# A change to a kernel

A Trainium2 kernel in raw Bass. Each change is traced through the code before it is run; then its result is given, and at the end why.

## The inputs

From the reference program:

~~~python
D_MODEL = 1024
BATCH = 1
SEQ = 512
DEPTH = 2
DEC_BATCH = 1
DEC_SEQ = 32
PAST_LEN = 256
CHUNK = 64
HEAD_DIM = 64
H_A = 8
H_B = 4
H_C = 16
D_A = H_A * HEAD_DIM
D_B = H_B * 2 * HEAD_DIM
D_C = H_C * HEAD_DIM
IN_AB = 3 * D_A + 3 * D_B
IN_C = 3 * D_C + H_C
A_LEFT_CHUNKS = 8
A_PAST = A_LEFT_CHUNKS * CHUNK
A_BAND = A_PAST + CHUNK
REL_CLIP = 128
D_FF = 2816
N_SUB = 3
MACARON_W = 0.5
Q_BLOCK = 128
EPS = 1e-6
NEG_INF = -1e30
FORGET_BIAS_INIT = 3.0
ATTN_SCALE = HEAD_DIM ** -0.5
kernel_name = 'hybrid_chunk_stream_encoder_step'
_drawn_inputs = setup_inputs
def setup_inputs(seed: int = 0) -> dict:
    key = jax.random.key(seed)
    ks = jax.random.split(key, 32)
    n_even = (DEPTH + 1) // 2
    n_odd = DEPTH // 2
    a_win = min(A_PAST, PAST_LEN)
    def nrm(k, shape, s):
        return jax.random.normal(k, shape, jnp.float32) * s
    return {
        'x_prompt': nrm(ks[0], (BATCH, SEQ, D_MODEL), 1.0),
        'x_sample': nrm(ks[1], (DEC_BATCH, DEC_SEQ, D_MODEL), 1.0),
        'c_prompt': nrm(ks[2], (BATCH, D_MODEL), 1.0),
        'c_sample': nrm(ks[3], (DEC_BATCH, D_MODEL), 1.0),
        'cache_a_k': nrm(ks[4], (n_even, DEC_BATCH, a_win, H_A, HEAD_DIM), 1.0),
        'cache_a_v': nrm(ks[5], (n_even, DEC_BATCH, a_win, H_A, HEAD_DIM), 1.0),
        'cache_b_k': nrm(ks[6], (n_even, DEC_BATCH, PAST_LEN, H_B, 2 * HEAD_DIM), 1.0),
        'cache_b_v': nrm(ks[7], (n_even, DEC_BATCH, PAST_LEN, H_B, 2 * HEAD_DIM), 1.0),
        'cache_c_k': nrm(ks[8], (n_odd, DEC_BATCH, PAST_LEN, H_C, HEAD_DIM), 1.0),
        'cache_c_v': nrm(ks[9], (n_odd, DEC_BATCH, PAST_LEN, H_C, HEAD_DIM), 1.0),
        'cache_c_logf': jax.nn.log_sigmoid(FORGET_BIAS_INIT + nrm(ks[10], (n_odd, DEC_BATCH, PAST_LEN, H_C), 1.0)),
        'w_ada': nrm(ks[11], (DEPTH, D_MODEL, 3 * N_SUB * D_MODEL), 0.1 * D_MODEL ** -0.5),
        'b_ada': nrm(ks[12], (DEPTH, 3 * N_SUB * D_MODEL), 0.02),
        'norm_pre': 1.0 + nrm(ks[13], (DEPTH, N_SUB, D_MODEL), 0.05),
        'norm_post': 1.0 + nrm(ks[14], (DEPTH, N_SUB, D_MODEL), 0.05),
        'ffn_w_gate': nrm(ks[15], (DEPTH, 2, D_MODEL, D_FF), D_MODEL ** -0.5),
        'ffn_w_up': nrm(ks[16], (DEPTH, 2, D_MODEL, D_FF), D_MODEL ** -0.5),
        'ffn_w_down': nrm(ks[17], (DEPTH, 2, D_FF, D_MODEL), D_FF ** -0.5),
        'w_in_ab': nrm(ks[18], (n_even, D_MODEL, IN_AB), D_MODEL ** -0.5),
        'w_out_ab': nrm(ks[19], (n_even, D_A + D_B, D_MODEL), (D_A + D_B) ** -0.5),
        'relpos_a': nrm(ks[20], (n_even, H_A, 2 * REL_CLIP + 1), 0.2),
        'lambda_b': nrm(ks[21], (n_even, 4, HEAD_DIM), 0.1),
        'subln_b': 1.0 + nrm(ks[22], (n_even, 2 * HEAD_DIM), 0.05),
        'w_in_c': nrm(ks[23], (n_odd, D_MODEL, IN_C), D_MODEL ** -0.5),
        'b_f': FORGET_BIAS_INIT + nrm(ks[24], (n_odd, H_C), 0.5),
        'w_out_c': nrm(ks[25], (n_odd, D_C, D_MODEL), D_C ** -0.5),
    }
def setup_inputs(seed=0):
    import zlib
    import numpy as np
    out = dict(_drawn_inputs(seed))
    spreads = {}
    factors = {'relpos_a': 2.927}
    for name, (base, spread) in spreads.items():
        noise = np.random.default_rng([zlib.crc32(name.encode()), seed]).standard_normal(out[name].shape)
        drawn = base * np.exp(spread * noise) if base else spread * noise
        out[name] = __import__('jax').numpy.asarray(drawn.astype(out[name].dtype))
    for name, factor in factors.items():
        out[name] = (out[name] * factor).astype(out[name].dtype)
    return out
~~~

## The kernel

This version passes the check below. Parts that the changes do not touch are left out, as marked.

~~~python
from contextlib import ExitStack
import numpy as np
import concourse.bass as bass
from concourse import mybir
F32 = mybir.dt.float32
F32R = mybir.dt.float32r
I32 = mybir.dt.int32
ALU = mybir.AluOpType
ACT = mybir.ActivationFunctionType
AX = mybir.AxisListType
P = 128
DM = 1024
KT = DM // P
SEQ, DEC, PAST = 512, 32, 256
TOK = SEQ + DEC
HALF = TOK // 2
# ... lines 17 to 20 left out
D_FF = 2816
FT = D_FF // P
HD = 64
REL = 128
NSUB = 6
# ... lines 26 to 29 left out
NRAW, NREG = 4, 3
KIND = ["ffn", "ab", "ffn", "ffn", "c", "ffn"]
JOB = 512
JOB_U = 4
JB = JOB // P
# ... lines 35 to 39 left out
HEAD = 3
# ... lines 41 to 44 left out
DCH = ((0, 8), (8, 7), (15, 7))
ONCE = {"ffn": 6, "ab": 2, "c": 2}
POOL_X = [(6, 7)] * 6
APART = {"ffn": (7,), "ab": (6, 7), "c": (6, 7)}
NORM_V = [(0, 1)] * 5 + [(0, 1, 2, 3)]
FL_DECAY = 15
STEPS = 14
LIN_STEPS = 12
# ... lines 53 to 64 stand in the diff
JOB_POS = {n: i for i, n in enumerate(JOB_ORDER)}
ITEMS = 2 * HEAD + FT - HEAD
def by_seven(j, f):
# ... lines 68 to 73 stand in the diff
    return sum(len(r) for q, r in SEVEN.items() if q < j) + f - SEVEN[j][0]
def ffn_index(j):
    return KIND[:j].count("ffn")
def piece_at(jobs, step):
    for first, n in jobs.items():
# ... lines 79 to 83 left out
class Plan:
# ... lines 85 to 89 left out
        self.hl_last = {}
# ... lines 91 to 94 left out
        self.count = {}
    def load(self, name, tiles, split=True, hl=None, behind=None):
# ... lines 97 to 118 left out
        self.hl_last[hl] = u["name"]
    def sums(self, j, f, v, a, b):
        g, u = self.units["g", j, f], self.units["u", j, f]
        for key, raw, hl in (("V", u, v), ("A", u, a), ("B", g, b)):
            w = dict(name=(key, j, f), slot=raw["slot"], landed=raw["landed"], behind=None, acc=None,
                     tiles=KT // 2 if key == "V" else KT)
# ... lines 125 to 145 left out
def head_slots(j):
# ... lines 147 to 151 left out
    last = [("d", j - 1, 7, c) for c in range(3)]
# ... lines 153 to 158 left out
def plan():
# ... lines 160 to 164 left out
    for j, kind in enumerate(KIND):
        apart = head_slots(j)
        if kind == "ffn":
# ... lines 168 to 172 left out
            for i, name in enumerate(seq):
                hl, behind = apart.get(name, (None, None))
                x, _, f = name
                if by_seven(j, f):
# ... lines 177 to 184 stand in the diff
                        s.load(name, KT, split=None)
                        s.sums(j, f, ("v", n % 2), a, b)
                        a, b, spare, other = b, a, other, spare
# ... lines 188 to 229 left out
def program(nc, ins, outs):
# ... lines 231 to 234 left out
    ws = plan()
# ... lines 236 to 264 left out
    with ExitStack() as ctx:
# ... lines 266 to 268 left out
        def sb_at(name, shape, dt, offset):
            return nc.alloc_sbuf_tensor_at(name, shape, dt, offset=offset)
        def size(shape):
            return int(np.prod(shape[1:])) * 4
# ... lines 273 to 281 left out
        h_hi = sb("h_hi", [P, KT, TOK], F32R)
        lo_at = cursor[0]
        h_lo = sb("h_lo", [P, KT, TOK], F32R)
# ... lines 285 to 290 left out
        sums = sb("sums", [P, 2, 3, HALF])
# ... lines 292 to 322 left out
        union = cursor[0]
# ... lines 324 to 327 left out
        slot_hi = {("r", i): w_hi[:, i] for i in range(NREG)}
        slot_lo = {("r", i): w_lo[:, i] for i in range(NREG)}
        def slots(kind, n, at, cols=P):
# ... lines 331 to 352 left out
        def w_all(s, tiles):
            return s if len(s.shape) == 4 else s[:, 0:tiles, :]
        def raw_all(u, s):
# ... lines 356 to 368 stand in the diff
        norm_rows = sb_at("norm_rows", [96, P], F32, rows_at + 512)
        ada_rows = sb_at("ada_rows", [72, 2, P], F32, rows_at + 1024)
        lam_in = sb_at("lam_in", [P, 4, HD], F32, rows_at + 2048)
        rel_in = sb_at("rel_in", [8, 257], F32, rows_at + 3072)
        rel_rev = sb_at("rel_rev", [8, 384], F32, rows_at + 3072 + 1056)
# ... lines 374 to 423 left out
        def half(a):
            return slice(a * HALF, (a + 1) * HALF)
# ... lines 426 to 447 left out
        unit_done = sem("unit_done")
# ... lines 449 to 466 left out
        gate_read = sem("gate_read")
        prod_done = sem("prod_done")
# ... lines 469 to 489 left out
        t_step = sem("t_step")
        t_hi_done = sem("t_hi_done")
        t_lo_done = sem("t_lo_done")
        w_summed = sem("w_summed")
        part_copied = sem("part_copied")
        gate_summed = sem("gate_summed")
        late_silu = sem("late_silu")
        up_summed = sem("up_summed")
# ... lines 498 to 500 left out
        job_coef = sem("job_coef")
# ... lines 502 to 571 left out
        class Stage:
            def __init__(self, kind, st):
# ... lines 574 to 578 left out
                first = 0 if kind == "ab" else 4
# ... lines 580 to 591 left out
        def stages(emit, kind, after_first=None):
# ... lines 593 to 685 left out
        def gu_items():
            return [(f, (a,)) for a in (0, 1) for f in range(HEAD)] + [(f, (0, 1)) for f in range(HEAD, FT)]
        items_gu = gu_items()
        def item_banks(i):
            f, halves = items_gu[i]
            if len(halves) == 2:
# ... lines 692 to 699 stand in the diff
            return work[:, (k // 2 + SEVEN[j][0]) % 2, half(k % 2)]
        def item_of(f):
            return HEAD + f
        def t_of(f):
            return {0: "P5", 1: "P6", 2: "P7", 3: "P4"}[(f - 6) // 4]
# ... lines 705 to 713 left out
        def _(sp):
# ... lines 715 to 722 left out
            def load(name, src, cols=P):
# ... lines 724 to 727 left out
                sp.dma_start(raw[:, u["slot"], 0:u["tiles"], 0:cols], src).then_inc(raw_in[u["slot"]], 16)
# ... lines 729 to 754 left out
            for j, kind in enumerate(KIND):
                if kind == "ffn":
# ... lines 757 to 766 left out
                    for m, c in down_units():
                        k0, tiles = DCH[c]
                        load(("d", j, m, c), down_d[j][m, :, k0:k0 + tiles, :])
                        load_ada()
                else:
                    if kind == "c":
                        load(("f", j), wfl_d, 16)
                    for st in range(8):
                        t = st // 2 if kind == "ab" else st
                        first = 12 * (st % 2) + t if kind == "ab" else t
# ... lines 777 to 804 left out
        def _(pool):
# ... lines 806 to 824 left out
            def cross(j, m, a):
# ... lines 826 to 835 left out
                product = nc.gpsimd.tensor_tensor(xy[:, half(n % 2)], xs, ys, ALU.mult)
# ... lines 837 to 892 left out
            def kv(st):
                if st.st < 8:
# ... lines 895 to 915 left out
                    settle(pool)
# ... lines 917 to 934 stand in the diff
                        last_end(j)
                    continue
                pool.wait_ge(unit_done, ws.after(("d", j - 1, 7, 2)))
                if kind == "ab":
                    nc.gpsimd.iota(dist_i[:], pattern=[[-1, SEQ]], base=SEQ - P, channel_multiplier=1)\
# ... lines 940 to 949 left out
        def _(pe):
            steps = [0]
            def out_part(j, m, k):
# ... lines 953 to 960 left out
                if k == KT - 1:
                    i.then_inc(unit_done, 1)
                    steps[0] += 1
                    assert ws.count[u["name"], 0] == steps[0], u["name"]
            def chunk(name, halves, out, hi, lo, k0=0, first=True, last=True, gradual=None, mid=None):
# ... lines 966 to 969 left out
                for k in range(u["tiles"]):
# ... lines 971 to 978 left out
                                                 stop=last and k == u["tiles"] - 1 and n == 2)
                m.then_inc(unit_done, 1)
# ... lines 981 to 1093 left out
            def head_bank(j, kind, a, i, name):
                if kind == "ffn":
                    item = HEAD * a + i // 2
                    up = name[0] == "u"
                    base = ITEMS * ffn_index(j)
                    b = item_banks(item)[int(up)][0]
                    if item >= 2:
                        pe.wait_ge(prod_done if up else gate_read, base + item - 1)
                    elif j > 0:
                        bank_free(j - 1, b)
                    elif up:
                        pe.wait_ge(job_coef, len(START))
# ... lines 1106 to 1131 left out
            def part_product(name, unit, kh, out, moving, begins, ready=None):
                u = U[unit]
                pe.wait_ge(lo_done, u["idx"] + 1)
                if ready is not None:
                    pe.wait_ge(*ready)
                w_h, w_l = slot_hi[u["hl"]], slot_lo[u["hl"]]
                hi, lo = moving
                for k in range(4):
                    for n, (w, mv) in enumerate(((w_h, hi), (w_h, lo), (w_l, hi))):
                        m = nc.tensor.matmul(out, w_tile(w, 4 * kh + k), mv[:, k, :], start=begins and k == 0 and n == 0,
                                             stop=k == 3 and n == 2, skip_group_check=not begins)
                m.then_inc(unit_done, 1)
                steps[0] += 1
# ... lines 1145 to 1167 stand in the diff
                for i in range(2 * HEAD, ITEMS):
                    f = items_gu[i][0]
                    if by_seven(j, f):
                        seven_products(j, f, i)
                        continue
                    for up, name in enumerate((("g", j, f), ("u", j, f))):
                        pe.wait_ge(prod_done if up else gate_read, base + i)
# ... lines 1175 to 1177 left out
            def project(j, kind):
                base = ITEMS * ffn_index(j)
                sums_behind = {f + 4: n for f, n in DN_JOBS[j].items()} if kind == "ffn" else {}
                groups_of = out_order(kind, j)
                for part, group in enumerate(groups_of):
                    for i, (name, halves) in enumerate(group):
# ... lines 1184 to 1188 left out
                        for a in halves:
                            if c == 0:
                                if m >= 2:
                                    pe.wait_ge(sq_done, last_before(j, m - 2, a) + 1)
# ... lines 1193 to 1206 stand in the diff
                            mid = {1: {3: lambda: spread(j, 0, 1)}}
                            if j + 1 < NSUB:
                                mid[2] = {3 if kind == "ffn" else 2: lambda: spread(j, 0, 2)}
# ... lines 1210 to 1212 left out
                        chunk(name, halves, out, *src, k0=DCH[c][0] if kind == "ffn" else 0, first=c == 0,
                              last=kind != "ffn" or c == len(DCH) - 1, mid=mid)
# ... lines 1215 to 1268 left out
            def stage(st):
# ... lines 1270 to 1290 left out
                def turn(i):
                    new, base = st.new, st.at("tr")
# ... lines 1293 to 1479 left out
            last = NSUB - 1
            for n, (src, a, t) in enumerate(nat_turns):
                if n == 0:
                    pe.wait_ge(y_done, last_before(last, 6, 1) + 1)
                elif n == 1:
                    pe.wait_ge(y_norm_v, y_norms(last, 0, KT - 1)[1])
# ... lines 1486 to 1491 left out
                if n == 3:
                    pe.wait_ge(y_done, last_before(last, 7, 1) + 1)
# ... lines 1494 to 1498 left out
        def _(act):
            def split(name):
                u = U[name]
                act.wait_ge(raw_in[u["slot"]], u["landed"])
                if u["hl_prev"] is not None:
                    act.wait_ge(unit_done, ws.after(u["hl_prev"]))
                if u["behind"] is not None:
                    act.wait_ge(unit_done, ws.count[u["behind"]])
                if name[0] in "AB":
                    act.wait_ge(w_summed, 4 * pair_number(*name[1:]) + (2 if name[0] == "A" else 4))
                dst = slot_hi[u["hl"]]
                src = raw[:, u["slot"], 4:8, :] if name[0] == "V" else raw_all(u, dst)
                nc.scalar.activation(w_all(dst, u["tiles"]), src, ACT.Copy).then_inc(hi_done, 1)
            def half_split(u, part):
                if part == 0:
                    act.wait_ge(raw_in[u["slot"]], u["landed"])
                    if u["hl_prev"] is not None:
                        act.wait_ge(unit_done, ws.after(u["hl_prev"]))
# ... lines 1517 to 1519 left out
            def take(j, m, a):
                n = last_before(j, m, a)
                i = n - 2 * KT * j
# ... lines 1523 to 1530 stand in the diff
                    q, b = slot_before(j, a, m)
                    if q in APART[KIND[j]]:
                        act.wait_ge(mean_done, 2 + 2 * j + b + 1)
                    elif q > 0:
# ... lines 1535 to 1542 left out
                for g, c, h in cols:
                    k = nc.scalar.activation(y[:, m, c], src[:, h], ACT.Identity,
                                             scale=co_gate[:, gate_at(j), m, g:g + 1], bias=zero[:, 0:1])
# ... lines 1546 to 1557 left out
            def rstd_out(j, a):
                act.wait_ge(spread_done, rstd_at(j, a, 1))
                nc.scalar.activation(rstd[:, a, :], root_bank(j, a, 1), ACT.Copy).then_inc(rstd_done, 1)
            def hidden(j, a, tiles):
                for m in tiles:
                    act.wait_ge(pre_done, 2 * KT * j + KT * a + m + 1)
                    act.wait_ge(job_coef, JOB_POS[6 * j + m // JB] + 1)
                    for g, c in groups(a):
                        k = nc.scalar.activation(h_hi[:, m, c], pre[:, m, c], ACT.Identity,
                                                 bias=co_shift[:, j % 2, m, g:g + 1], scale=1.0)
                    k.then_inc(h_hi_done, 1)
            def gate(j, i):
# ... lines 1570 to 1576 stand in the diff
                nc.scalar.activation(hidden_work(i), gate_out(i, False), ACT.Silu).then_inc(gate_read, 1)
            def act_part(j, i):
                base = ITEMS * ffn_index(j)
                f, halves = items_gu[i]
                act.wait_ge(prod_done, base + i + 1)
                if j == 0 and f == 8:
                    act.wait_ge(rel_dram, 32)
# ... lines 1584 to 1637 stand in the diff
            def turned_x(n):
                a, t = nat_last[n]
# ... lines 1640 to 1643 left out
            def tail_ffn(j):
                take(j, 6, 0)
                if j + 1 == NSUB:
# ... lines 1647 to 1650 left out
                    act.wait_ge(unit_done, ws.count[("d", j, 7, 1), 1])
# ... lines 1652 to 1733 left out
            def head_ffn(j):
                if j == 0:
                    head_first()
                else:
# ... lines 1738 to 1746 left out
                    gate(j, 2)
                    act_part(j, 2)
# ... lines 1749 to 1759 stand in the diff
                    f = items_gu[i][0]
                    if by_seven(j, f):
                        seven_item(j, f, i)
# ... lines 1763 to 1773 stand in the diff
                    else:
                        split(("g", j, f + 1) if f + 1 < FT else ("d", j, 0, 0))
                    act_part(j, i)
            def project_mixer(j, kind):
                act.wait_ge(s_ps, off["c"]["s"] * (1 if kind == "ab" else 2))
                act.wait_ge(pv_done, off["c"]["pv"] + (40 if kind == "c" else 0))
                load_table(2 * j + 1, ACT.Sqrt)
# ... lines 1781 to 1786 left out
            def project_ffn(j):
                names = [("d", j, m, c) for m, c in down_units()]
                load_table(2 * j + 1, ACT.Sqrt)
# ... lines 1790 to 1796 stand in the diff
                        take(j, m, 0)
# ... lines 1798 to 1807 left out
            for m in range(KT):
                if m in X_ACT:
                    act.wait_ge(xt_ps, m + 1)
                    nc.scalar.activation(x[:, m, :], turned_x0(m), ACT.Copy).then_inc(x_copied_a, 1)
# ... lines 1812 to 1818 left out
            def rows_of(i):
                act.wait_ge(rows_ps, i + 1)
                nc.scalar.activation(start_rows(i), start_bank(i)[:, :], ACT.Copy).then_inc(rows_out, 1)
# ... lines 1822 to 1854 left out
            def stage(st):
                order, att = st.order, st.att
                plan_t = tr_plan(st)
                def evac(k, a=None):
# ... lines 1859 to 1862 left out
                    nc.scalar.activation(two(dst) if a is None else dst[:, half(a)], src, ACT.Copy,
                                         scale=HD ** -0.5 if k == 2 else 1.0).then_inc(kv_evac, 1)
# ... lines 1865 to 1960 left out
            def b_root(h0, h1):
# ... lines 1962 to 1964 left out
                nc.scalar.activation(heads, heads, ACT.Sqrt, scale=1.0 / P, bias=eps[:, 0:1]).then_inc(b_std, 1)
            def normed_hi(hd, src, src_dec):
                act.wait_ge(ot_ps, 2 * hd + 1)
                nc.scalar.activation(o_hi[:, 4 + hd, 0:SEQ], src, ACT.Copy).then_inc(o_hi_done, 1)
                act.wait_ge(ot_ps, 2 * hd + 2)
                nc.scalar.activation(o_hi[:, 4 + hd, SEQ:TOK], src_dec, ACT.Copy).then_inc(o_hi_done, 1)
            def empty_forget():
                for n, (dst, k) in enumerate(((lf_nat, 0), (dqT, 1))):
                    act.wait_ge(fl_ps, 2 + n)
                    nc.scalar.activation(dst[:, 0:QT, :], ps_s[:, k, 0:64].rearrange("p (t h) -> p t h", h=16),
                                         ACT.Copy).then_inc(fl_act, 1)
                    nc.scalar.activation(dst[0:DEC, QT, :], ps_s[0:DEC, k, 64:80], ACT.Copy).then_inc(fl_act, 1)
# ... lines 1977 to 1987 left out
        def _(dve):
            def split(name):
                u = U[name]
                dve.wait_ge(hi_done, u["idx"] + 1)
                w_h, w_l = slot_hi[u["hl"]], slot_lo[u["hl"]]
                src = raw[:, u["slot"], 4:8, :] if name[0] == "V" else raw_all(u, w_l)
                nc.vector.tensor_tensor(w_all(w_l, u["tiles"]), src,
                                        w_all(w_h, u["tiles"]).bitcast(F32), ALU.subtract).then_inc(lo_done, 1)
            def weight_sums(j, f):
# ... lines 1997 to 1999 left out
                dve.wait_ge(lo_done, U["V", j, f]["idx"] + 1)
# ... lines 2001 to 2005 left out
                dve.wait_ge(w_summed, done + 3)
# ... lines 2007 to 2062 stand in the diff
                    .then_inc(prod_done, 1)
            halves_split = [0]
# ... lines 2065 to 2080 left out
            def accumulate(n, k):
                u = U["ada", n, k]
                nth = JOB_POS[n] - len(START)
                if k == 0 and nth > 0:
                    dve.wait_ge(job_summed, JOB_POS[n])
# ... lines 2086 to 2102 left out
            def coefs(n):
                j, kind, tiles = coef_of(n)
# ... lines 2105 to 2109 left out
                dve.wait_ge(job_summed, JOB_POS[n] + 1)
# ... lines 2111 to 2116 left out
                if kind == 0:
                    nc.vector.tensor_tensor(co_shift[:, par, tiles, :], src, bias, ALU.add).then_inc(job_coef, 1)
# ... lines 2119 to 2121 left out
                if kind == 1:
                    nc.vector.scalar_tensor_tensor(co_scale[:, par, tiles, :], co_tmp[:], 1.0, gain, ALU.add, ALU.mult)\
                        .then_inc(job_coef, 1)
# ... lines 2125 to 2169 left out
            def scale(j, a, m):
# ... lines 2171 to 2209 left out
            def product(j, i):
                base = ITEMS * ffn_index(j)
                f, halves = items_gu[i]
                dve.wait_ge(gate_read, base + i + 1)
                dve.wait_ge(unit_done, ws.count[("u", j, f), halves[-1]])
                nc.vector.tensor_tensor(hidden_work(i), hidden_work(i), gate_out(i, True), ALU.mult).then_inc(prod_done, 1)
            def act_low(j, i):
                base = ITEMS * ffn_index(j)
                f, halves = items_gu[i]
                c = columns(halves)
                dve.wait_ge(act_hi_done, base + i + 1)
                dve.wait_ge(prod_done, base + i + 1)
                nc.vector.tensor_tensor(act_lo[:, f, c], work[:, f % 2, c], act_hi[:, f, c].bitcast(F32), ALU.subtract)\
                    .then_inc(act_lo_done, 1)
# ... lines 2224 to 2322 left out
            def head_ffn(j):
                if j == 0:
                    head_first()
                else:
# ... lines 2327 to 2349 left out
                    scale(j, 1, 7)
                    low(j, 1, 6)
                    low(j, 1, 7)
# ... lines 2353 to 2365 stand in the diff
                for i in range(2 * HEAD, ITEMS):
                    f = items_gu[i][0]
                    if by_seven(j, f):
                        seven_item(j, f, i)
                        continue
                    if f > HEAD:
                        split(("u", j, f))
# ... lines 2373 to 2382 stand in the diff
                        split(("V", j, f + 1))
                        weight_sums(j, f + 1)
# ... lines 2385 to 2390 stand in the diff
                    product(j, i)
                    if f + 1 == first_seven(j):
                        split(("B", j, f + 1))
                    act_low(j, i)
                    if f - 2 in GU_JOBS[j]:
                        coefs(GU_JOBS[j][f - 2])
            def project_ffn(j):
                names = [("d", j, m, c) for m, c in down_units()]
                held = None
# ... lines 2400 to 2406 stand in the diff
                        add_squares(j, held, 0)
                        add_squares(j, held, 1)
                        held = None
                    p = piece_at(DN_JOBS[j], i)
                    if p is not None:
                        accumulate(*p)
                    if c == 2 and 0 < m < 6:
                        if p is not None and p[1] == JOB_U - 1:
                            held = m
# ... lines 2416 to 2447 left out
            nc.vector.tensor_tensor(lam_p, lam_in[:, 0:4:2, :], lam_in[:, 1:4:2, :], ALU.mult).then_inc(lam_done, 1)
# ... lines 2449 to 2496 left out
            def stage(st):
                order, att = st.order, st.att
                lag = 3 if att == "b" else 2
                def add_bias(j):
# ... lines 2501 to 2508 left out
                    if att == "a":
# ... lines 2510 to 2514 left out
                        lo = 0 if t else P
# ... lines 2516 to 2699 left out
~~~

## The check

Each version is built for the chip and then run in the instruction-level simulator with its race detector on. The run must end, and the outputs must be finite and agree with the reference within bounds. A version can fail by a data race, a semaphore race, a deadlock, NaN or inf, wrong values, a read of memory that it has not written, or a refusal by the build. The simulator fills memory that was never written with NaN and refuses most reads of bytes that still belong to an earlier tile. The race detector takes semaphore waits and drains, with what follows from them, as order. Queue order serves between TensorE's matmuls and transposes, except in the row-tile case below; on another engine it does not order a compute instruction's write after an earlier compute instruction's read, whatever the distance. It also counts as data races, when nothing orders them, two engines on one PSUM bank and 32-partition quadrant, reads included; two matmuls from different row tiles of one tiling mode into one bank and quadrant; and two Pool instructions in which different Q7 cores both read or both write the same 16 partitions, the cores being counted from each operand's start partition. A wait on an engine's compute instruction covers its earlier compute instructions. Most reads of SBUF or PSUM bytes last written under another tensor's name are refused, padding included.

## Change 1, to the kernel above

~~~diff
--- before.py
+++ after.py
@@ -53,12 +53,12 @@
 SCORE_STEPS = {0: 2, 2: 2, 4: 4, 8: 2}
 TURN_STEPS = {"a": (4, 8, 12), "c": (4, 8, 12), "b": (5, 9, 13), None: (4, 8, 12)}
 GU_JOBS = {0: {f: 4 + i for i, f in enumerate((4, 6, 8, 10, 12, 14, 16, 18))},
-           2: {f: 16 + i for i, f in enumerate((4, 7, 10, 13, 16, 19))},
-           3: {f: 25 + i for i, f in enumerate((4, 6, 8, 10, 12, 14, 16, 18))},
+           2: {f: 16 + i for i, f in enumerate((11, 13, 15, 17, 19))},
+           3: {f: 25 + i for i, f in enumerate((9, 11, 13, 15, 17, 19))},
            5: {}}
-DN_JOBS = {0: {4 * i: 12 + i for i in range(4)}, 2: {5 * i: 22 + i for i in range(3)},
-           3: {5 * i: 33 + i for i in range(3)}, 5: {}}
-SEVEN = {5: range(5, FT)}
+DN_JOBS = {0: {4 * i: 12 + i for i in range(4)}, 2: {4 * i: 21 + i for i in range(4)},
+           3: {4 * i: 31 + i for i in range(4)}, 5: {4: 35}}
+SEVEN = {2: range(5, 11), 3: range(5, 9), 5: range(5, FT)}
 LATE = (range(12, 17), range(17, FT), ())
 PARTS = ("P1", "P5", "P6", "P3", "P7", "P2", "P4")
 JOB_ORDER = list(START) + list(range(4, NJOB))
@@ -68,6 +68,10 @@
     return f in SEVEN.get(j, ())
 def first_seven(j):
     return SEVEN[j][0] if j in SEVEN else None
+def held_back(j):
+    return j in SEVEN and SEVEN[j].stop == FT
+def seven_before(j):
+    return len([q for q in SEVEN if q < j])
 def gate_at(j):
     return 2 if j == NSUB - 1 else j % 2
 def pair_number(j, f):
@@ -177,8 +181,9 @@
                     n = f - SEVEN[j][0]
                     if n == 0 and x == "g":
                         spare, a, b = (("r", (s.regular + k) % NREG) for k in range(3))
-                        s.hl_last["b", 0] = ("u", j, f - 1)
-                        other = ("b", 0)
+                        other = ("b", 0) if held_back(j) else ("b", 1)
+                        if held_back(j):
+                            s.hl_last[other] = ("u", j, f - 1)
                     if x == "g":
                         s.load(name, KT, hl=spare)
                     else:
@@ -356,13 +361,18 @@
             r = raw[:, u["slot"], 0:u["tiles"], 0:s.shape[-1]]
             return r.rearrange("p (f h) n -> p f h n", h=2) if len(s.shape) == 4 else r
         act_f = sb_at("act_f", [P, FT, TOK], F32, union + size([1, FT, TOK]))
-        t_at = union + size([1, 6, TOK])
-        t_hi, t_lo, t_f = {}, {}, {}
-        for k in range(4):
-            at = t_at + k * size([1, 4, TOK])
-            t_hi[k + 1] = sb_at(f"t_hi{k}", [P, 4, HALF], F32R, at)
-            t_lo[k + 1] = sb_at(f"t_lo{k}", [P, 4, HALF], F32R, at + size([1, 2, TOK]))
-            t_f[k + 1] = sb_at(f"t_f{k}", [P, 4, HALF], F32, at + size([1, 2, TOK]))
+        t_hi, t_lo, t_f = ({j: {} for j in SEVEN} for _ in range(3))
+        for held, tiles in ((True, (6, 10, 14, 18)), (False, (14, 18, FT + 14, FT + 18))):
+            for k, tile in enumerate(tiles):
+                at = union + size([1, tile, TOK])
+                hi = sb_at(f"t_hi{tile}_{held}", [P, 4, HALF], F32R, at)
+                lo = sb_at(f"t_lo{tile}_{held}", [P, 4, HALF], F32R, at + size([1, 2, TOK]))
+                whole = sb_at(f"t_f{tile}_{held}", [P, 4, HALF], F32, at + size([1, 2, TOK]))
+                for j in SEVEN:
+                    if held_back(j) == held:
+                        t_hi[j][k + 1], t_lo[j][k + 1], t_f[j][k + 1] = hi, lo, whole
+        slot_hi["b", 1], slot_lo["b", 1] = (sb_at(f"b_slot{t}", [P, KT, P], F32R, union + size([1, t, TOK]))
+                                            for t in (12, FT + 12))
         x_nat = sb_at("x_nat", [P, QT + 1, DM], F32, union)
         rows_at = union + size([1, QT + 1, DM])
         c_rows = sb_at("c_rows", [16, P], F32, rows_at)
@@ -692,8 +702,8 @@
                 return (0, 1), (2, 3)
             return (i % 2,) * 2, (2 + i % 2,) * 2
         T_ORDER = (3, 1, 2, 4)
-        def seven_banks(f):
-            if (FT - f) % 2 == 0:
+        def seven_banks(j, f):
+            if (SEVEN[j].stop - f) % 2 == 0:
                 return bank(0), bank(1), ps_s[:, 0, 0:HALF]
             return bank(2), bank(3), ps_s[:, 1, 0:HALF]
         def kept(j, k):
@@ -917,18 +927,11 @@
                     for src, (dp, ds) in zip((k_nat, v_nat), kv_out[n]):
                         pool.dma_start(dp[st.tile_of(0)], src[:, st.new, 0:QT, :]).then_inc(kv_stored[st.new], 16)
                         pool.dma_start(ds[st.tile_of(0)], src[0:DEC, st.new, QT, :]).then_inc(kv_stored[st.new], 16)
-            def up_sums(j):
-                for f in SEVEN[j]:
-                    n = pair_number(j, f)
-                    pool.wait_ge(part_copied, 4 * n + 4)
-                    nc.gpsimd.tensor_tensor(kept(j, 3), kept(j, 3), kept(j, 2), ALU.add).then_inc(up_summed, 1)
             dec_rows = dec_scratch.rearrange("h (o n) -> h o n", o=1)
             pool.wait_ge(rel_done, 2)
             pool.dma_start(rel_rows[:, :], rel_rev[:]).then_inc(rel_dram, 16)
             for j, kind in enumerate(KIND):
                 if kind == "ffn":
-                    if j in SEVEN:
-                        up_sums(j)
                     if j + 1 < NSUB:
                         ffn_end(j)
                     else:
@@ -1145,23 +1148,26 @@
                 assert ws.count[name, 1] == steps[0], (name, steps[0])
             def seven_products(j, f, i):
                 n, base = pair_number(j, f), ITEMS * ffn_index(j)
-                x_bank, z_bank, w_bank = seven_banks(f)
+                x_bank, z_bank, w_bank = seven_banks(j, f)
                 def of_h(tiles, a):
                     return h_hi[:, tiles, half(a)], h_lo[:, tiles, half(a)]
                 def of_t(k):
-                    return t_hi[k], t_lo[k]
+                    return t_hi[j][k], t_lo[j][k]
                 first, second = slice(0, 4), slice(4, 8)
                 if f == SEVEN[j][0]:
-                    pe.wait_ge(t_lo_done, 4 * (n // len(SEVEN[j]) + 1))
-                    pe.wait_ge(prod_done, base + i)
+                    pe.wait_ge(t_lo_done, 4 * seven_before(j) + 4)
+                    if (SEVEN[j].stop - f) % 2:
+                        pe.wait_ge(prod_done, base + i)
+                    else:
+                        pe.wait_ge(gate_read, base + i)
                 pe.wait_ge(prod_done, base + i - 1)
                 part_product(("P1", j, f), ("g", j, f), 0, x_bank, of_h(first, 0), True)
                 part_product(("P5", j, f), ("A", j, f), 1, z_bank, of_t(1), True)
-                part_product(("P6", j, f), ("B", j, f), 0, x_bank, of_t(2), False, (part_copied, 4 * n + 1))
-                part_product(("P3", j, f), ("B", j, f), 1, z_bank, of_h(second, 1), False, (part_copied, 4 * n + 2))
-                part_product(("P7", j, f), ("A", j, f), 0, x_bank, of_t(3), False, (part_copied, 4 * n + 3))
+                part_product(("P6", j, f), ("B", j, f), 0, x_bank, of_t(2), False, (part_copied, 3 * n + 1))
+                part_product(("P3", j, f), ("B", j, f), 1, z_bank, of_h(second, 1), False, (part_copied, 3 * n + 2))
+                part_product(("P7", j, f), ("A", j, f), 0, x_bank, of_t(3), False, (part_copied, 3 * n + 3))
                 part_product(("P2", j, f), ("g", j, f), 1, w_bank, of_h(second, 0), True)
-                part_product(("P4", j, f), ("V", j, f), 0, x_bank, of_t(4), False, (part_copied, 4 * n + 4))
+                part_product(("P4", j, f), ("V", j, f), 0, x_bank, of_t(4), False, (up_summed, n + 1))
             def gate_up(j):
                 base = ITEMS * ffn_index(j)
                 sums_at = {f + 2: n for f, n in GU_JOBS[j].items()}
@@ -1193,14 +1199,14 @@
                                     pe.wait_ge(y_done, last_before(j, m - 2, a) + 1)
                                 elif kind == "ffn":
                                     pe.wait_ge(prod_done if m else gate_read, base + ITEMS)
-                                    if j in SEVEN:
+                                    if held_back(j):
                                         pe.wait_ge(prod_done, base + ITEMS - 1)
-                        if kind == "ffn" and m == 0 and j not in SEVEN:
+                        if kind == "ffn" and m == 0 and not held_back(j):
                             pe.wait_ge(act_lo_done, base + HEAD + sum(DCH[c]))
                         out = {a: bank(2 * (m % 2) + a) for a in halves}
                         src = (act_hi, act_lo) if kind == "ffn" else (o_hi, o_lo)
                         mid = None
-                        if kind == "ffn" and m == 0 and j in SEVEN:
+                        if kind == "ffn" and m == 0 and held_back(j):
                             mid = {k: lambda at=base + item_of(DCH[c][0] + k) + 1: pe.wait_ge(act_lo_done, at)
                                    for k in range(DCH[c][1])}
                         if part == 2:
@@ -1523,8 +1529,9 @@
                 act.wait_ge(unit_done, ws.count[item_unit(j, m), a])
                 src = bank(2 * (m % 2) + a)
                 gated = j + 1 < NSUB
+                if m % JB == 0:
+                    act.wait_ge(job_coef, JOB_POS[6 * j + 4 + m // JB] + 1)
                 if m == 0:
-                    act.wait_ge(job_coef, JOB_POS[6 * j + 5] + 1)
                     act.wait_ge(mean_done, 2 + 2 * j)
                     dst = sums[:, a, 0:2, :]
                 else:
@@ -1570,7 +1577,9 @@
                 base = ITEMS * ffn_index(j)
                 f, halves = items_gu[i]
                 act.wait_ge(unit_done, ws.count[("g", j, f), halves[-1]])
-                if i >= 2:
+                if by_seven(j, f - 1):
+                    act.wait_ge(prod_done, base + i)
+                elif i >= 2:
                     act.wait_ge(act_lo_done, base + i - 1)
                 elif j > 0:
                     act.wait_ge(mean_done, 2 + 2 * j)
@@ -1584,54 +1593,56 @@
                 nc.scalar.activation(act_hi[:, f, columns(halves)], work[:, f % 2, columns(halves)], ACT.Copy)\
                     .then_inc(act_hi_done, 1)
             def block_highs(j, ks):
-                n = len([q for q in SEVEN if q < j])
                 for k in ks:
-                    act.wait_ge(t_step, 8 * n + {3: 3, 1: 5, 2: 6, 4: 8}[k])
-                    nc.scalar.activation(t_hi[k][:], t_f[k][:], ACT.Copy, scale=-1.0 if k < 3 else 1.0)\
+                    act.wait_ge(t_step, 8 * seven_before(j) + {3: 3, 1: 5, 2: 6, 4: 8}[k])
+                    nc.scalar.activation(t_hi[j][k][:], t_f[j][k][:], ACT.Copy, scale=-1.0 if k < 3 else 1.0)\
                         .then_inc(t_hi_done, 1)
             def late_high(j, f):
                 act.wait_ge(prod_done, ITEMS * ffn_index(j) + item_of(f) + 1)
-                if f >= 6:
+                if held_back(j) and f >= 6:
                     act.wait_ge(unit_done, ws.count[(t_of(f), j, FT - 1), 1])
                 nc.scalar.activation(act_hi[:, f, :], act_f[:, f, :], ACT.Copy).then_inc(act_hi_done, 1)
             def seven_item(j, f, i):
                 n, base = pair_number(j, f), ITEMS * ffn_index(j)
-                x_bank, z_bank, _ = seven_banks(f)
-                first, last = f == SEVEN[j][0], f == FT - 1
+                x_bank, z_bank, _ = seven_banks(j, f)
+                first, last = f == SEVEN[j][0], f + 1 == SEVEN[j].stop
+                held = held_back(j)
                 def keep(part, src, dst):
                     act.wait_ge(unit_done, ws.count[(part, j, f), 1])
                     nc.scalar.activation(kept(j, dst), src, ACT.Copy).then_inc(part_copied, 1)
+                if not first and not last:
+                    split(("V", j, f + 1))
                 if first:
                     act.wait_ge(act_lo_done, base + i - 1)
                 else:
                     act.wait_ge(prod_done, base + i)
                 keep("P1", x_bank, 0)
-                if first:
+                if last:
+                    split(("g", j, f + 1) if f + 1 < FT else ("d", j, 0, 0))
+                elif first:
                     split(("g", j, f + 1))
-                if last:
-                    split(("d", j, 0, 0))
-                else:
                     split(("V", j, f + 1))
                 if first:
                     act.wait_ge(act_lo_done, base + i)
                 keep("P5", z_bank, 3)
+                if not first and not held:
+                    late_high(j, f - 1)
                 keep("P6", x_bank, 1)
-                if last:
+                if not last:
+                    split(("A", j, f + 1))
+                elif held:
                     for q in range(SEVEN[j][0], 9):
                         late_high(j, q)
-                else:
-                    split(("A", j, f + 1))
                 act.wait_ge(gate_summed, 2 * n + 1)
                 nc.scalar.activation(kept(j, 1), kept(j, 1), ACT.Silu).then_inc(late_silu, 1)
-                keep("P7", x_bank, 2)
-                if last:
+                if not last:
+                    split(("B", j, f + 1))
+                elif held:
                     for q in range(9, 12):
                         late_high(j, q)
-                else:
-                    split(("B", j, f + 1))
                 act.wait_ge(gate_summed, 2 * n + 2)
                 nc.scalar.activation(kept(j, 0), kept(j, 0), ACT.Silu).then_inc(gate_read, 1)
-                if f + 2 < FT:
+                if f + 2 < SEVEN[j].stop:
                     split(("g", j, f + 2))
             def load_table(n, func):
                 nc.scalar.activation(warm[:, n:n + 1], eps[:, 0:1], func)
@@ -1749,11 +1760,11 @@
                 for i in range(HEAD, 2 * HEAD):
                     f = items_gu[i][0]
                     gate(j, i)
-                    if i == HEAD:
-                        split(("g", j, HEAD))
                     if i == HEAD + 2:
                         split(("u", j, HEAD))
                     act_part(j, i)
+                    if i == HEAD:
+                        split(("g", j, HEAD))
             def gate_up(j):
                 head_ffn(j)
                 for i in range(2 * HEAD, ITEMS):
@@ -1763,11 +1774,14 @@
                         continue
                     if f > HEAD:
                         split(("u", j, f))
+                    if by_seven(j, f - 1):
+                        late_high(j, f - 1)
+                    if f + 2 == first_seven(j):
+                        block_highs(j, T_ORDER[0:2])
                     gate(j, i)
                     if f + 2 == first_seven(j):
-                        block_highs(j, T_ORDER[0:2])
+                        block_highs(j, T_ORDER[2:4])
                     if f + 1 == first_seven(j):
-                        block_highs(j, T_ORDER[2:4])
                         for key in "gVA":
                             split((key, j, f + 1))
                         split(("B", j, f + 1))
@@ -1790,7 +1804,7 @@
                 for i, (m, c) in enumerate(down_units()):
                     if i + 1 < len(names):
                         split(names[i + 1])
-                    if j in SEVEN and m == 0:
+                    if held_back(j) and m == 0:
                         for f in LATE[c]:
                             late_high(j, f)
                     if c == 2 and m < 6:
@@ -2007,56 +2021,59 @@
                 nc.vector.tensor_tensor(g2, g1, g2, ALU.add).then_inc(w_summed, 1)
             def block_sums(j, steps):
                 first, second = slice(0, 4), slice(4, 8)
+                t = {k: t_f[j][k][:] for k in (1, 2, 3, 4)}
                 def whole(k, tiles, a):
-                    return t_f[k][:], h_hi[:, tiles, half(a)].bitcast(F32), h_lo[:, tiles, half(a)].bitcast(F32), ALU.add
-                sums = (whole(1, first, 1), whole(3, second, 1), (t_f[3][:], t_f[3][:], t_f[1][:], ALU.subtract),
-                        whole(2, first, 0), (t_f[1][:], t_f[1][:], t_f[2][:], ALU.subtract),
-                        (t_f[2][:], t_f[2][:], t_f[3][:], ALU.add), whole(4, second, 0),
-                        (t_f[4][:], t_f[2][:], t_f[4][:], ALU.subtract))
-                n = 8 * len([q for q in SEVEN if q < j])
+                    return t[k], h_hi[:, tiles, half(a)].bitcast(F32), h_lo[:, tiles, half(a)].bitcast(F32), ALU.add
+                sums = (whole(1, first, 1), whole(3, second, 1), (t[3], t[3], t[1], ALU.subtract),
+                        whole(2, first, 0), (t[1], t[1], t[2], ALU.subtract), (t[2], t[2], t[3], ALU.add),
+                        whole(4, second, 0), (t[4], t[2], t[4], ALU.subtract))
                 for k in steps:
                     if k == 0:
                         dve.wait_ge(h_lo_done, 2 * KT * (j + 1))
-                    dve.wait_ge(t_step, n + k)
+                    dve.wait_ge(t_step, 8 * seven_before(j) + k)
                     nc.vector.tensor_tensor(*sums[k]).then_inc(t_step, 1)
             def block_lows(j, ks):
-                n = len([q for q in SEVEN if q < j])
                 for k in ks:
-                    dve.wait_ge(t_hi_done, 4 * n + T_ORDER.index(k) + 1)
-                    nc.vector.scalar_tensor_tensor(t_lo[k][:], t_f[k][:], -1.0 if k < 3 else 1.0, t_hi[k][:].bitcast(F32),
-                                                   ALU.mult, ALU.subtract).then_inc(t_lo_done, 1)
+                    dve.wait_ge(t_hi_done, 4 * seven_before(j) + T_ORDER.index(k) + 1)
+                    nc.vector.scalar_tensor_tensor(t_lo[j][k][:], t_f[j][k][:], -1.0 if k < 3 else 1.0,
+                                                   t_hi[j][k][:].bitcast(F32), ALU.mult, ALU.subtract).then_inc(t_lo_done, 1)
             def late_low(j, f):
                 dve.wait_ge(act_hi_done, ITEMS * ffn_index(j) + item_of(f) + 1)
                 nc.vector.tensor_tensor(act_lo[:, f, :], act_f[:, f, :], act_hi[:, f, :].bitcast(F32), ALU.subtract)\
                     .then_inc(act_lo_done, 1)
             def seven_item(j, f, i):
                 n, base = pair_number(j, f), ITEMS * ffn_index(j)
-                x_bank, z_bank, w_bank = seven_banks(f)
-                last = f == FT - 1
+                x_bank, z_bank, w_bank = seven_banks(j, f)
+                first, last = f == SEVEN[j][0], f + 1 == SEVEN[j].stop
+                held = held_back(j)
                 if not last:
                     split(("g", j, f + 1))
                     split(("V", j, f + 1))
                     weight_sums(j, f + 1)
                 else:
-                    split(("d", j, 0, 0))
+                    split(("g", j, f + 1) if f + 1 < FT else ("d", j, 0, 0))
+                if not first and not held:
+                    late_low(j, f - 1)
                 dve.wait_ge(unit_done, ws.count[("P3", j, f), 1])
-                dve.wait_ge(part_copied, 4 * n + 3)
+                dve.wait_ge(part_copied, 3 * n + 3)
                 nc.vector.tensor_tensor(kept(j, 1), kept(j, 1), z_bank, ALU.add).then_inc(gate_summed, 1)
-                if last:
+                if not last:
+                    split(("A", j, f + 1))
+                elif held:
                     for q in range(SEVEN[j][0], 9):
                         late_low(j, q)
-                else:
-                    split(("A", j, f + 1))
+                dve.wait_ge(unit_done, ws.count[("P7", j, f), 1])
+                nc.vector.tensor_tensor(kept(j, 3), kept(j, 3), x_bank, ALU.add).then_inc(up_summed, 1)
+                if not last:
+                    split(("B", j, f + 1))
+                elif held:
+                    for q in range(9, 12):
+                        late_low(j, q)
                 dve.wait_ge(unit_done, ws.count[("P2", j, f), 1])
                 nc.vector.tensor_tensor(kept(j, 0), kept(j, 0), w_bank, ALU.add).then_inc(gate_summed, 1)
                 dve.wait_ge(late_silu, n + 1)
                 dve.wait_ge(up_summed, n + 1)
                 nc.vector.scalar_tensor_tensor(act_f[:, f, half(1)], kept(j, 1), -1.0, kept(j, 3), ALU.mult, ALU.mult)
-                if last:
-                    for q in range(9, 12):
-                        late_low(j, q)
-                else:
-                    split(("B", j, f + 1))
                 dve.wait_ge(gate_read, base + i + 1)
                 dve.wait_ge(unit_done, ws.count[("P4", j, f), 1])
                 nc.vector.scalar_tensor_tensor(act_f[:, f, half(0)], kept(j, 0), -1.0, x_bank, ALU.mult, ALU.mult)\
@@ -2353,13 +2370,14 @@
                     product(j, 2)
                     act_low(j, 2)
                 for i in range(HEAD, 2 * HEAD):
+                    product(j, i)
+                    act_low(j, i)
                     if i == HEAD:
                         split(("g", j, HEAD))
-                    product(j, i)
-                    act_low(j, i)
-                    if j in SEVEN:
-                        block_sums(j, range(2 * (i - HEAD), 2 * (i - HEAD) + 2))
-                split(("u", j, HEAD))
+                    elif i == HEAD + 2:
+                        split(("u", j, HEAD))
+                    if j in SEVEN and i > HEAD:
+                        block_sums(j, range(2 * (i - HEAD) - 2, 2 * (i - HEAD)))
             def gate_up(j):
                 head_ffn(j)
                 jobs = {2 * f: n for f, n in GU_JOBS[j].items()}
@@ -2373,10 +2391,10 @@
                     p = piece_at(jobs, 2 * f)
                     if p is not None:
                         accumulate(*p)
-                    if j in SEVEN and f == HEAD:
-                        block_sums(j, (6, 7))
+                    if by_seven(j, f - 1):
+                        late_low(j, f - 1)
                     if f + 2 == first_seven(j):
-                        block_lows(j, T_ORDER[0:2])
+                        block_sums(j, (4, 5))
                     if f + 1 == first_seven(j):
                         block_lows(j, T_ORDER[2:4])
                         split(("g", j, f + 1))
@@ -2385,6 +2403,9 @@
                         split(("A", j, f + 1))
                     else:
                         split(("g", j, f + 1) if f + 1 < FT else ("d", j, 0, 0))
+                    if f + 2 == first_seven(j):
+                        block_sums(j, (6, 7))
+                        block_lows(j, T_ORDER[0:2])
                     p = piece_at(jobs, 2 * f + 1)
                     if p is not None:
                         accumulate(*p)
@@ -2400,7 +2421,7 @@
                 for i, (m, c) in enumerate(down_units()):
                     if i + 1 < len(names):
                         split(names[i + 1])
-                    if j in SEVEN and m == 0:
+                    if held_back(j) and m == 0:
                         for f in LATE[c]:
                             late_low(j, f)
                     if held is not None:
~~~

### Trace

1. The diff in order.
- Tables: `GU_JOBS`, `DN_JOBS` redistributed; `SEVEN` gains j=2 (f 5..10) and j=3 (f 5..8). `held_back` and `seven_before` are new.
- Plan: the fourth weight slot is `("b", 0)` for j=5 and `("b", 1)` for j=2, 3.
- SBUF: `t_hi/t_lo/t_f` become per j; new places at tiles 14, 18, FT+14, FT+18; slot b1 at tiles 12 and FT+12.
- `seven_banks(j, f)`: parity from `SEVEN[j].stop`.
- Pool: `up_sums` removed.
- PE: `part_copied` at 3 per item; P4 waits `up_summed`; a choice of `gate_read` or `prod_done` at the first item.
- `project`: conditions by `held_back`.
- ACT: `take`, `gate`, `block_highs`, `late_high`, `seven_item`, the head splits and `gate_up` reordered.
- DVE: `block_sums`, `block_lows`, `seven_item`, the head splits and `gate_up` reordered.

2. Job tables. The numbers run 4..11, 12..15, 16..20, 21..24, 25..30, 31..34, 35: each once, as before. `take` for j=5 needs `JOB_POS[34]` at m=0 (in `DN_JOBS[3]`) and `JOB_POS[35]` at m=4. Job 35 has its four pieces at down steps 4..7 of j=5, and `sums_behind` puts its sum at 8. With three chunks per m, m=4 ends near step 14, so the coefficient comes first. Closed on the printed lines; the load sequence of those ada pieces is left out.

3. SBUF places. `size([1, 2, TOK])` is 1088 floats; `t_hi` is 4*272 = 1088 floats, so tile 14 holds hi at 14-15 and lo/f at 16-17. Slot b1 needs 8*128 = 1024 floats and fits tiles 12-13. The sevens of j=2 write `act_hi`/`act_f` tiles 5..10, below 12. Does the later `act_hi[:, 12]` overwrite b1 while TensorE reads it? `gate(j, i)` for f=12 first waits `unit_done` of `("g", j, 12)`, behind all seven products in TensorE order. It closes. Whether the mixer's last DMAs out of this region are finished before j=2 rests on lines left out.

4. Banks. j=2, f=5: 11-5 = 6, even, banks 0, 1. They held f=4's gate, and `pe.wait_ge(gate_read, base + i)` covers that read. f=6 uses banks 2, 3 behind `prod_done, base + i - 1`, which covers f=4's product. Last, f=10: 1, odd, banks 2, 3; the regular f=11 then takes its g banks behind `gate_read` and its u banks behind `prod_done`. Closed.

5. The removed Pool add. Before, x_bank after P7 was copied to `kept(j, 2)` and Pool added it to `kept(j, 3)`. Now VectorE does `kept(j, 3) + x_bank`, with one PSUM input, which the Trainium skill's PSUM page allows (at most one tensor input from PSUM). It waits `("P7", j, f)`, and P4, the next write to x_bank, waits `up_summed, n + 1`. The copy of P5 into `kept(j, 3)` is covered by `part_copied, 3 * n + 3`. Copies per item are P1, P5, P6, so 3n+1..3n+3 are right. Closed.

6. Late highs and lows of a seven that is not held. ACT runs `late_high(j, f - 1)` after P5's copy; VectorE runs `late_low(j, f - 1)` before it waits for P3. P1 and P5 of f need splits made earlier, so ACT gets there. At f=11 the regular branch does f=10's pair ahead of its own `act_part` and `act_low`; the counts of `act_hi_done` and `act_lo_done` stay in item order. Closed.

7. Head splits. ACT now issues `split(("g", j, HEAD))` after `act_part(j, 3)`, and u at i=5. VectorE splits g after `act_low(j, 3)` and u after `act_low(j, 5)`. The order g, u is the same on both, and nothing earlier on VectorE needs them. `block_sums` runs steps 0,1 at i=4 and 2,3 at i=5, so `t_step` stands at 4 on entry to `gate_up` for j=2 (`seven_before(2)` = 0). Closed.

8. The regular item f=3 of j=2, where `f + 2 == first_seven(j)` (5). ACT's new stream:
- `if f > HEAD` is false; no split.
- `block_highs(j, T_ORDER[0:2])`, k = 3, 1: waits `t_step` >= 3 and >= 5.
- `gate(j, 6)`.
- `block_highs(j, T_ORDER[2:4])`, k = 2, 4: waits `t_step` >= 6 and >= 8 (`{3: 3, 1: 5, 2: 6, 4: 8}`).
- f+1 = 4 is not 5, so the `else`: `split(("g", j, f + 1))`, that is g of f=4, incrementing `hi_done`.

VectorE's new stream for the same item:
- `block_sums(j, (4, 5))`: `t_step` rises to 6.
- f+1 is not 5, so the `else`: `split(("g", j, 4))`, beginning `dve.wait_ge(hi_done, u["idx"] + 1)`.
- only then `block_sums(j, (6, 7))`, which brings `t_step` to 8.

9. Can both streams proceed? ACT stands at k=4 with `t_step` = 6 and needs 8; its `split` of g4 comes behind that wait on its own in-order queue. VectorE stands at `hi_done` for g4 and issues steps 6 and 7 only behind that wait. Each waits for the other.

Could `hi_done` already be high enough? The split of g4 is the increment that its own `idx + 1` counts, and the ACT splits follow load order: g3 at i=3, u3 at i=5, then g4 in this `else`. No earlier g4 split is printed in the loop or the i=3..5 head. Could `t_step` come from elsewhere? Its only printed increment is in `block_sums`, and each step waits `8 * seven_before(j) + k` exactly, so a foreign increment would spoil those counts.

10. The earlier version for comparison. ACT's f=3 item waited only for `t_step` 3 and 5 before the g4 split, with k = 2, 4 at f=4. VectorE ran `block_sums(j, (6, 7))` before its split of g4. Hence no cycle there. The new version moved ACT's second pair forward across its split and VectorE's last sums backward across its own. The finding is a circular wait.

11. Remaining places. At f=4 VectorE's `block_lows(j, T_ORDER[2:4])` would wait for `t_hi_done` 3 and 4, which ACT never reaches. `pe.wait_ge(t_lo_done, 4 * seven_before(j) + 4)` at f=5 starves in the same way. j=3 and j=5 have the same structure at f=3, with `t_step` offsets 8 and 16.

12. Weighing. Banks, counts, the PSUM add and the new places close on the printed lines. The one certain fault is the cycle at j=2, f=3: ACT at `t_step` >= 8 and VectorE at `hi_done` for `("g", 2, 4)`. It depends on no timing and comes before any new seven product. The forecast is a deadlock.

Verdict before the run: it deadlocks (chance of passing: 4 in 100).

### Result

The version deadlocked.

~~~text
DeadlockException: Deadlock detected!
simulate(): machine quiescent with 48 timeline(s) still parked — deadlock:
  core 0 I-1494: parked on SemWait { wait: SyncWait { sync_type: semaphore, id: 143, ant_name: Some("y_done"), wait_mode: sem_ge_imm, wait_value: Some(33), wait_reg: None }, receive_overhead_ns: 35 }
  core 0 I-23210: parked on SemWait { wait: SyncWait { sync_type: semaphore, id: 162, ant_name: Some("t_step"), wait_mode: sem_ge_imm, wait_value: Some(8), wait_reg: None }, receive_overhead_ns: 8 }
  core 0 I-28366: parked on SemWait { wait: SyncWait { sync_type: semaphore, id: 121, ant_name: Some("hi_done"), wait_mode: sem_ge_imm, wait_value: Some(109), wait_reg: None }, receive_overhead_ns: 7 }
  core 0 I-521: parked on SemWait { wait: SyncWait { sync_type: semaphore, id: 123, ant_name: Some("lo_done"), wait_mode: sem_ge_imm, wait_value: Some(109), wait_reg: None }, receive_overhead_ns: 0 }
[cut]
~~~

## Trying a fix

Steps 8 and 9 found this cycle: I-23210 is ScalarE at `t_step` 8, I-28366 VectorE at `hi_done` 109; `lo_done` 109 likely waits downstream. The list is cut. ScalarE's second pair must follow its g split; moving it there keeps VectorE's new order.

~~~diff
--- before.py
+++ after.py
@@ -1780,6 +1780,4 @@
                         block_highs(j, T_ORDER[0:2])
                     gate(j, i)
-                    if f + 2 == first_seven(j):
-                        block_highs(j, T_ORDER[2:4])
                     if f + 1 == first_seven(j):
                         for key in "gVA":
@@ -1788,4 +1786,6 @@
                     else:
                         split(("g", j, f + 1) if f + 1 < FT else ("d", j, 0, 0))
+                    if f + 2 == first_seven(j):
+                        block_highs(j, T_ORDER[2:4])
                     act_part(j, i)
             def project_mixer(j, kind):
~~~

ScalarE now splits g of f=4 before it waits for `t_step` 8, so VectorE passes its split and issues steps 6 and 7. `act_part` still follows, and VectorE's product needs only `gate_read`, already given. The counts and the order of `t_hi_done` stay. The same lines serve j=3 and j=5. The risk is a fault that the deadlock hid: the early use of tiles 12 to 21 after the mixer rests on left-out lines. Chance of passing: 77 in 100.

The patched version passed the check.

The run confirms that the cycle is gone and nothing it hid fails the check; the patched version was not run on a chip. The patch cures the fault. It gives up only the second pair's place ahead of the g split. "must follow" is too strong: VectorE's `block_sums(j, (6, 7))` ahead of its split would also do. "needs only `gate_read`" is false: `product` also waits for `unit_done` of `("u", j, f)`.

## Why change 1 failed

The rule is that two in-order streams may not each hold, behind a wait, the increment that the other is waiting for. It comes from the kernel's waits and queue order. Before the change, ScalarE's split stood ahead of its second pair of highs, and VectorE's last sums stood ahead of its split.

A chip would hang too: the waits are in the program, and the Trainium skill's TensorE page calls both queues strict FIFO (not run).

The trace in hindsight. Steps 8 and 9 decided it. Step 7's "on entry to `gate_up`" is inexact: `gate_up` first calls `head_ffn`, which runs those sums, so `t_step` comes to 4 for the start of the loop in `gate_up`. Step 11 is false in part: it says that ScalarE never reaches `t_hi_done` 3 and 4. Its k=2 waits only for `t_step` 6, which VectorE's `block_sums(j, (4, 5))` supplies, so `t_hi_done` comes to 3 and only the fourth increment is missing. The starvation that step 11 draws from it still holds. Steps 2 and 3 rested partly on left-out lines; the pass of the patched version clears the rest of the change for the check.

To carry over. When a change moves work across a handshake on two in-order engines, write both new streams side by side and check that no wait on one stands ahead of the increment that the other needs before it can answer.
